# A change to a kernel

A Trainium2 kernel in Tile. Each change is traced through the code before it is run; then its result is given, and at the end why.

## The inputs

From the reference program:

~~~python
D_MODEL = 1024
BATCH = 1
SEQ = 512
DEPTH = 2
GRID_W = 64
CTX_LEN = 256
EPS = 1e-6
CONV_DIM = 512
CONV_K = 31
MLSTM_HEADS = 4
MLSTM_DIM = 1024
MLSTM_HEAD_DIM = MLSTM_DIM // MLSTM_HEADS
MLSTM_CHUNK = 64
M_INIT = -1e30
ATTN_HEADS = 8
ATTN_KV_HEADS = 2
ATTN_GROUP = ATTN_HEADS // ATTN_KV_HEADS
ATTN_HEAD_DIM = 64
ATTN_DIM = ATTN_HEADS * ATTN_HEAD_DIM
KV_DIM = ATTN_KV_HEADS * ATTN_HEAD_DIM
Q_BLOCK = 128
ROPE_THETA = 10000.0
D_FF = 2816
FFN_CONV_K = 3
N_BRANCH = 3
IN_SIZES = (2 * CONV_DIM, 3 * MLSTM_DIM, MLSTM_DIM, 4 * MLSTM_HEADS, ATTN_DIM, KV_DIM, KV_DIM, N_BRANCH * D_MODEL)
N_IN = sum(IN_SIZES)
kernel_name = "hybrid_conv_mlstm_gqa_prefix_dit_block"
_drawn_inputs = setup_inputs
def setup_inputs(seed: int = 0) -> dict:
    key = jax.random.key(seed)
    ks = jax.random.split(key, 32)
    f32 = jnp.float32
    D = D_MODEL
    L = DEPTH
    def nrm(i, shape, scale):
        return jax.random.normal(ks[i], shape, f32) * scale
    fb = jnp.linspace(3.0, 6.0, MLSTM_HEADS, dtype=f32)
    zh = jnp.zeros((MLSTM_HEADS,), f32)
    gate_base = jnp.concatenate([zh, fb, zh, fb])
    return {
        "x": nrm(0, (BATCH, SEQ, D), 1.0),
        "c": nrm(1, (BATCH, D), 1.0),
        "ctx": nrm(2, (BATCH, CTX_LEN, D), 1.0),
        "c_ctx": nrm(3, (D,), 1.0),
        "ada_w": nrm(4, (L, D, 6 * D), 0.5 * D ** -0.5),
        "ada_b": nrm(5, (L, 6 * D), 0.02),
        "norm1_w": 1.0 + nrm(6, (L, D), 0.02),
        "norm2_w": 1.0 + nrm(7, (L, D), 0.02),
        "w_in": nrm(8, (L, D, N_IN), D ** -0.5),
        "branch_gate_b": nrm(9, (L, N_BRANCH * D), 0.02),
        "conv_dw_w": nrm(10, (L, CONV_K, CONV_DIM), CONV_K ** -0.5),
        "conv_dw_b": nrm(11, (L, CONV_DIM), 0.02),
        "conv_ln_w": 1.0 + nrm(12, (L, CONV_DIM), 0.02),
        "conv_ln_b": nrm(13, (L, CONV_DIM), 0.02),
        "w_conv_out": nrm(14, (L, CONV_DIM, D), CONV_DIM ** -0.5),
        "mlstm_gate_b": gate_base + nrm(15, (L, 4 * MLSTM_HEADS), 0.1),
        "mlstm_norm_w": 1.0 + nrm(16, (L, MLSTM_DIM), 0.02),
        "w_mlstm_out": nrm(17, (L, MLSTM_DIM, D), MLSTM_DIM ** -0.5),
        "q_norm_w": 1.0 + nrm(18, (L, ATTN_HEAD_DIM), 0.02),
        "k_norm_w": 1.0 + nrm(19, (L, ATTN_HEAD_DIM), 0.02),
        "w_attn_out": nrm(20, (L, ATTN_DIM, D), ATTN_DIM ** -0.5),
        "w_out": nrm(21, (L, D, D), D ** -0.5),
        "ffn_w_up": nrm(22, (L, D, 2 * D_FF), D ** -0.5),
        "ffn_conv_w": nrm(23, (L, FFN_CONV_K, 2 * D_FF), FFN_CONV_K ** -0.5),
        "ffn_conv_b": nrm(24, (L, 2 * D_FF), 0.02),
        "ffn_w_down": nrm(25, (L, D_FF, D), D_FF ** -0.5),
    }
def setup_inputs(seed=0):
    import zlib
    import numpy as np
    out = dict(_drawn_inputs(seed))
    spreads = {}
    factors = {'norm1_w': 7.08,
     'norm2_w': 6.32,
     'branch_gate_b': 8.0,
     'conv_dw_b': 8.0,
     'conv_ln_w': 8.0,
     'conv_ln_b': 8.0,
     'mlstm_norm_w': 8.0,
     'q_norm_w': 8.0,
     'k_norm_w': 8.0,
     'ffn_conv_b': 6.809}
    for name, (base, spread) in spreads.items():
        noise = np.random.default_rng([zlib.crc32(name.encode()), seed]).standard_normal(out[name].shape)
        drawn = base * np.exp(spread * noise) if base else spread * noise
        out[name] = jnp.asarray(drawn.astype(out[name].dtype))
    for name, factor in factors.items():
        out[name] = (out[name] * factor).astype(out[name].dtype)
    return out
~~~

## The kernel

This version passes the check below. Parts that the changes do not touch are left out, as marked.

~~~python
from collections import deque
from contextlib import ExitStack
import numpy as np
import concourse.bass as bass
import concourse.tile as tile
from concourse import mybir
F32 = mybir.dt.float32
F32R = mybir.dt.float32r
AF = mybir.ActivationFunctionType
ALU = mybir.AluOpType
AX = mybir.AxisListType
PSUM = bass.MemoryType.PSUM
DRAM = bass.MemoryType.DRAM
D = 1024
KC = D // 128
L = 512
C = 256
T = L + C
DEPTH = 2
EPS = 1e-6
CONV = 512
TAPS = 31
HALF = TAPS // 2
NH = 4
HD = 256
AH = 8
DFF = 2816
NF = DFF // 128
GRID_W = 64
GP = HALF + L + HALF + C + HALF
CW = L + HALF + C
XO, CO = HALF, HALF + L + HALF
NEG = -1e30
O_CONV, O_Q, O_K, O_V, O_O = 0, 1024, 2048, 3072, 4096
O_G, O_AQ, O_AK, O_AV, O_BG = 5120, 5136, 5648, 5776, 5904
UNIT = 4
BLOCKS = (1400, 1368)
HEADS = [["c o0 o1 q v", "0:D1 2:S0 6:R0 9:S1 18:D2 22:V0 24:R1 26:S2 41:R2 44:V1 60:V2 60:D*"]] * 3 +     [["c o0 o1 b b x0", "0:D1 2:S0 6:R0 9:S1 18:D2 24:R1 26:S2 28:V0 40:R2 44:V1 52:s 56:V2"]]
HEADS1 = [["c o1 q v", "2:S0 4:D1 18:R0 25:S1 41:R1 42:V0 60:V1 60:D*"]] + [["c o0 o1 q v", "2:S0 4:D1 18:R0 25:S1 41:R1 42:V0 61:V1 61:D*"]] * 2 +     [["c o0 o1 b b x0", "2:S0 4:D1 15:R0 21:S1 35:R1 38:V0 51:V1 51:s"]]
COMMON = dict(
    gates=[(branch, m) for branch in (1, 0, 2) for m in range(KC)],
    rows_gap=4, mask_gap=2, prep=2)
OPT = [dict(COMMON, partial=2, score_gap=5, heads=HEADS, early=1, first_max=5, send_gap=2, norm_gap=8, first="G v",
            fgroups=[4, 4, 4, 4, 2, 4], skew=2,
            exp2=(0, 1, 2, 3, 4, 5), lo_pool=(0, 1, 2, 5),
            ylo="p", add="d", dve_lo=(0, 2, 4, 6)),
       dict(COMMON, partial=3, score_gap=4, heads=HEADS1, early=1, first_max=8, send_gap=3, norm_gap=11, first="Q g K o v",
            fgroups=[4, 3, 4, 4, 3, 4], skew=1,
            exp2=(0, 1, 2), lo_pool=(2, 5),
            ylo="d", add="p", dve_lo=(0, 1, 3, 5, 6, 7))]
ENGINES = {mybir.EngineType.PE, mybir.EngineType.DVE, mybir.EngineType.Activation, mybir.EngineType.Pool,
           mybir.EngineType.SP}
def span(a, n=128):
    return tuple(range(a, a + n))
def ffn_order(opt):
    out, waiting, i = [], None, 0
    groups = opt["fgroups"]
    for g, n in enumerate(groups):
        for j in range(n):
            if g < len(groups) - 1 and j == min(opt["skew"], n - 1) and waiting:
                out.append(waiting)
                waiting = None
            out.append(("up", i + j, 1))
        if waiting:
            out.append(waiting)
        waiting = ("down", i, n)
        i += n
    return out + [waiting]
PARS = dict(n1=(0, 8), adab=(8, 48), n2=(56, 8), cb=(64, 4), gb=(68, 1), qw=(69, 1), kw=(70, 1), fw0=(71, 66), fb0=(137, 22),
            bg=(159, 24), cw=(183, 124), lnw=(307, 4), lnb=(311, 4), mnw=(315, 8), fw1=(323, 66), fb1=(389, 22))
NPAR, NPRE, NHALF = 411, 56, 159
def layout(inp):
    f = {k: np.asarray(v) for k, v in inp.items()}
    x, ctx = f["x"][0], f["ctx"][0]
    arr = {}
    arr["xt"] = np.ascontiguousarray(np.concatenate([x, ctx], 0).T.reshape(KC, 128, T))
    cc = np.zeros((128, KC, 2), np.float32)
    cc[:, :, 0] = f["c"][0].reshape(KC, 128).T
    cc[:, :, 1] = f["c_ctx"].reshape(KC, 128).T
    arr["cc"] = cc
    arr["aw"] = np.ascontiguousarray(
        f["ada_w"].reshape(DEPTH, KC, 128, 6, 1024).transpose(0, 3, 1, 2, 4))
    par = np.zeros((DEPTH, 128, NPAR), np.float32)
    def put(l, name, a):
        o, n = PARS[name]
        par[l, :, o:o + n] = a
    for l in range(DEPTH):
        cols = lambda v: v.reshape(-1, 128).T
        put(l, "n1", cols(f["norm1_w"][l]))
        put(l, "n2", cols(f["norm2_w"][l]))
        put(l, "adab", cols(f["ada_b"][l]))
        put(l, "bg", cols(f["branch_gate_b"][l]))
        put(l, "cw", f["conv_dw_w"][l].reshape(TAPS, 4, 128).transpose(2, 1, 0).reshape(128, 124))
        put(l, "cb", cols(f["conv_dw_b"][l]))
        put(l, "lnw", cols(f["conv_ln_w"][l]))
        put(l, "lnb", cols(f["conv_ln_b"][l]))
        g = f["mlstm_gate_b"][l]
        gb = np.zeros((128, 1), np.float32)
        for i, p in ((0, 0), (1, 64), (2, 32), (3, 96)):
# ... lines 100 to 149 left out
RAW, PB, CB = 3, 4, 10
# ... lines 151 to 192 left out
class Filler:
    def __init__(self, each=None):
        self.queue, self.late, self.each = deque(), [], each
    def add(self, *works):
        self.queue.extend(works)
    def chain(self, work):
        n = next(work, None)
        if n is not None:
            self.late.append([n, work])
    def tick(self):
        due = []
        for w in self.late:
            w[0] -= 1
            if w[0] <= 0:
                due.append(w)
# ... lines 208 to 233 left out
def build(tc, A):
# ... lines 235 to 237 left out
    with ExitStack() as es:
        es.enter_context(tc.manual_schedule(engines=ENGINES))
        cp = es.enter_context(tc.tile_pool(name="cst", bufs=1))
        xp = es.enter_context(tc.tile_pool(name="xp", bufs=8))
        wp = es.enter_context(tc.tile_pool(name="wp", bufs=3))
        tp = es.enter_context(tc.tile_pool(name="tp", bufs=1))
# ... lines 244 to 246 left out
        class Two:
            def __init__(self):
                self.tiles = mm(512), mm(512)
            def __getitem__(self, at):
                p_, c_ = at
# ... lines 252 to 267 left out
        def alloc(tag, bufs, w, dt=F32):
            return tp.tile([128, w], dt, tag=tag, name=nm(tag), bufs=bufs)
        def big():
            return xp.tile([128, T], F32, tag="big", name=nm("big"))
        def t3(w=T):
            return alloc("t3", 3, w)
        def sg2():
            return alloc("sig", 2, T)
        def tb(dt=F32, w=T):
            return alloc("B", 8, w, dt)
        def tcc(dt=F32, w=T):
            return alloc("C", CB, w, dt)
        def tac(w, dt=F32):
            return alloc("AC", 4, w, dt)
        def tgl(w, dt=F32):
            return alloc("G", 2, w, dt)
# ... lines 284 to 306 left out
        for l in range(DEPTH):
            p_ = cp.tile([128, NPRE], F32, name=f"pre{l}")
            sp.dma_start(out=p_, in_=A["par"][l, :, 0:NPRE])
            pre.append(p_)
# ... lines 311 to 323 left out
        def layer_pars(l):
            p_ = tp.tile([128, NPAR - NPRE], F32, tag="par", name=nm("par"), bufs=1)
            sp.dma_start(out=p_, in_=A["par"][l, :, NPRE:NPAR])
            pars.append(p_)
# ... lines 328 to 340 left out
        def ada(l, vecs):
            order = [(vec, k) for vec in vecs for k in range(KC)]
            ahead = deque()
            def load():
                if order:
                    vec, k = order.pop(0)
                    ahead.append([ada_load(l, vec, k, j) for j in range(2)])
            for _ in range(AHEAD):
                load()
                yield
            for vec in vecs:
                acc = pv()
                for k in range(KC):
                    r = ahead.popleft()
                    for g in range(4):
                        pe.matmul(acc[32 * g:32 * g + 32, 0:256], cs[:, k, :], r[g // 2][:, g % 2 * 256:g % 2 * 256 + 256],
                                  start=(k == 0), stop=(k == KC - 1), tile_position=(0, 32 * g))
                    load()
                    yield
                yield from ada_end(l, vec, acc)
                yield
        def ada_end(l, vec, acc):
            rows = t3()[:, 0:256]
            copy(rows, acc[:, 0:256])
# ... lines 365 to 373 left out
        def ada_first():
            room = [tb] * 8 + [tcc] * 8 + [lambda w: tac(w)] * 4 + [lambda w: alloc("P", PB, w)] * 4 + \
                   [lambda w: tgl(w)] * 2 + [lambda w: alloc("sig", 2, w)] * 2 + [lambda w: alloc("rb", 2, w)] * 2 + \
# ... lines 377 to 380 left out
            def load(f, vec):
                rs = []
                for k in range(KC):
                    rs.append(next(room)(w=512))
                    sp.dma_start(out=rs[k], in_=A["aw"][0, vec, k, :, 512 * f:512 * f + 512])
                loaded.append(rs)
            def product(f, vec, rs):
                acc, row = pv(), t3()[:, 0:512] if vec else alloc("den", 1, 512)
                for k in range(KC):
                    c_ = 32 * (k % 4)
                    pe.matmul(acc[c_:c_ + 32, :], cs[:, k, :], rs[k][:, 0:512], start=(k < 4), stop=(k >= 4), tile_position=(0, c_))
                copy(row, acc)
                return f, vec, row
            def end(f, vec, row):
                tr = sm()
                for g in range(4):
                    pe.matmul(tr[:, 2 * g:2 * g + 2], row[:, 128 * g:128 * g + 128], pick, start=True, stop=True)
                o = vec * 8 + 4 * f
                dve.tensor_tensor(out=mods[0][:, o:o + 4, :], in0=tr[:, 0:8].rearrange("p (g s) -> p g s", s=2),
                                  in1=par(0, "adab", o, 4).rearrange("p (g o) -> p g o", o=1).to_broadcast([128, 4, 2]),
                                  op=ALU.add)
            for p_ in parts[:3]:
                load(*p_)
            W.load(RAW)
            load(*parts[3])
            yield
            a = product(*parts[0], loaded[0])
            b = product(*parts[1], loaded[1])
            end(*a)
            end(*b)
            yield
            a = product(*parts[2], loaded[2])
            yield
            b = product(*parts[3], loaded[3])
            end(*a)
            yield
            end(*b)
            yield
        def ada_dve(l, vec, streams=2):
            accs = [[alloc("P", PB, 512) for _ in range(2)] for _ in range(streams)]
            order = [(k, j) for k in range(KC) for j in range(2)]
            ahead = ada_load(l, vec, *order[0])
            yield
            for i, (k, j) in enumerate(order):
                r_, ahead = ahead, ada_load(l, vec, *order[i + 1]) if i + 1 < len(order) else None
                for q in range(streams):
                    a_ = accs[q][j]
                    if k == 0:
                        dve.tensor_scalar(out=a_, in0=r_, scalar1=cs[:, k, q:q + 1], scalar2=None, op0=ALU.mult)
                    else:
                        dve.scalar_tensor_tensor(out=a_, in0=r_, scalar=cs[:, k, q:q + 1], in1=a_, op0=ALU.mult, op1=ALU.add)
                yield
            acc = pv()
            for q in range(streams):
                for g in range(4):
                    pe.matmul(acc[32 * g:32 * g + 32, 0:256], unit[:, 1 - q:33 - q],
                              accs[q][g // 2][:, (g % 2) * 256:(g % 2) * 256 + 256],
                              start=(q == 0), stop=(q == streams - 1), tile_position=(0, 32 * g))
            yield from ada_end(l, vec, acc)
            yield
        pending = []
        def background(n=1):
            for _ in range(n):
                while pending:
                    try:
                        next(pending[0])
                        break
                    except StopIteration:
                        pending.pop(0)
        def background_all():
            while pending:
                background()
        X, XC = (0, L, 0), (L, C, 1)
        XA, XB = (0, L // 2, 0), (L // 2, L // 2, 0)
        def ones_sum(src, a, n):
            ps = sm()
            for i, s_ in enumerate(src):
                pe.matmul(ps[:, 0:n], one.to_broadcast([128, 128]), s_[:, a:a + n], start=(i == 0),
                          stop=(i == len(src) - 1))
            return ps
        def spread(src, w, row=0):
            r = sm()
            for g in range(4):
                pe.matmul(r[:, g * w:g * w + w], ident[:, 32 * g + row:32 * g + row + 1].to_broadcast([128, 128]), src[:, 0:w],
                          start=True, stop=True)
            return r
        def send_rows(out, src, w, row=0):
            for g in range(4):
                (sp, act)[g % 2].dma_start(out=out[:, g * w:g * w + w],
                             in_=src[32 * g + row:32 * g + row + 1, 0:w].rearrange("p (o n) -> p o n", o=1).to_broadcast([1, 128, w]))
        def row_sums(srcs, a, w):
            ps = sm()
            for i, s_ in enumerate(srcs):
                for g in range(4):
                    pe.matmul(ps[32 * g:32 * g + 32, 0:w], one.to_broadcast([128, 32]), s_[:, a + g * w:a + g * w + w],
                              start=(i == 0), stop=(i == len(srcs) - 1), tile_position=(0, 32 * g))
            return ps
        def rsqrt(out, sums, scale):
            act.activation(out=out, in_=sums, func=AF.Sqrt, scale=scale, bias=eps)
            dve.reciprocal(out, out)
        def rstd(srcs, a, n, cnt):
            w = n // 4
# ... lines 483 to 502 left out
        class Norm:
            def __init__(self, l, nw, sc0, sh0, opt):
                self.opt = opt
                self.l, self.sc0, self.sh0, self.nw = l, sc0, sh0, nw
                self.acc = alloc("rs", 2, T)
# ... lines 508 to 510 left out
            def square(self, k, x, seg):
                o, n, s = seg
                if k == 0:
                    act.activation(out=self.acc[:, o:o + n], in_=x[:, o:o + n], func=AF.Square)
# ... lines 515 to 517 left out
                if k < KC - 1:
                    dve.tensor_tensor(out=self.acc[:, o:o + n], in0=self.acc[:, o:o + n], in1=q[:, o:o + n], op=ALU.add)
                else:
                    self.last[seg] = q
            def scale_early(self, xs, every):
                ps, y, at = sm(), self.last[every][:, 0:T // 4], ((0, L // 4, 0), (L, C // 4, L // 4))
                for o, w, c_ in at:
                    for i, s_ in enumerate((self.acc, self.last[every])):
# ... lines 526 to 528 left out
                rsqrt(y, ps[:, 0:T // 4], 1.0 / D)
                r = mm(T)
                for o, w, c_ in at:
# ... lines 532 to 542 left out
            def parts(self):
                if self.amul is None:
                    self.factors()
                if not self.hs:
                    for k in range(KC):
                        self.hs.append((xp.tile([128, T], F32R, tag="hh", name=nm("hh")),
# ... lines 549 to 557 left out
            def block_parts(self, y, seg, k):
# ... lines 559 to 561 left out
                lo_part(hl[:, o:o + n], y, hh[:, o:o + n], dve if k in self.opt["dve_lo"] else pool)
# ... lines 563 to 569 left out
            def apply(self, xs, seg, n, each):
                self.parts()
                o, w = seg[0], seg[1] // 4
                ps = row_sums([self.acc, self.last[seg]], o, w)
                y = self.last[seg][:, o:o + w]
                rsqrt(y, ps[:, 0:w], 1.0 / D)
# ... lines 576 to 601 left out
            return [("w_in", k * 128, cols) for k in range(KC)]
        def split(src, w, make, eng=None):
            hi, lo = make(), make()
            for a, b in stretches(w):
                copy(hi[:, a:b], src[:, a:b])
                lo_part(lo[:, a:b], src[:, a:b], hi[:, a:b], eng)
            return hi, lo
        xscr = dp.tile([KC, 128, T], F32, name="xscr")
        xs = []
        for k in range(KC):
            t = big()
            sp.dma_start(out=t, in_=A["xt"][k])
            xs.append(t)
        norm = Norm(0, "n1", 8, 0, OPT[0])
        more = lambda u: alloc("P", PB, UNIT * 128)
        room = lambda: tac(UNIT * 128, F32R)
        W = Weights(nc, A["ws"], 0, wp, more, room)
        first = ada_first()
        next(first)
        layer = open_banks(0)
        for k in range(KC):
            norm.square(k, xs[k], (0, T, 0))
        norm.scale_early(xs, (0, T, 0))
        for f in range(2):
            next(first)
            norm.factors(4 * f, 4)
            for k in range(4 * f, 4 * f + 4):
                for seg in (X, XC):
                    norm.apply_scaled(xs, seg, [k])
                if k == 1:
                    next(first)
                elif k == 2:
                    next(first)
                elif k == 3:
                    W.split(RAW)
        fill = Filler()
        for l in range(DEPTH):
            opt = OPT[l]
            on = lambda name: dict(a=act, d=dve, p=pool)[opt[name]]
            wc = l < DEPTH - 1
            tq = T if wc else L
            if l:
                layer = open_banks(l)
            both, own = [X, XC], [X, XC] if wc else [X]
            layer_pars(l)
            if l:
                W = W.next
            if wc:
                W.next = Weights(nc, A["ws"], l + 1, wp, more, room)
            plans.append(W.blocks)
            hs = norm.hs
            if l == 0:
                pending.append(ada(0, (2, 4, 3, 5)))
            count = [0]
            taps = deque()
            def each():
                count[0] += 1
                if count[0] % 3 == 0:
                    background()
                if taps and count[0] % 2:
                    taps.popleft()()
            fill.each = each
            mx_ = {}
            gb = par(l, "gb")
            gate = [-1] * 128
            for i in range(4):
                gate[i] = O_G + i
                gate[32 + i] = O_G + 8 + i
                gate[64 + i] = O_G + 4 + i
                gate[96 + i] = O_G + 12 + i
            NB = T // 128
            bias = tp.tile([128, 8, 21], F32, tag="bias", name=nm("bias"))
            emt = tp.tile([128, T // 256, 128], F32, tag="emt", name=nm("emt"))
            rdram = dp.tile([36, T], F32, name=f"rows{l}")
            offs, o = {}, 0
            for d in range(1, NB):
                offs[d] = o
                o += NB - d
            R = slice(0, 36)
            def mgates(gp):
                def rows(back):
                    out = []
                    for (no, n), so in (((0, L), C), ((L, C), 0)):
                        nat = slice(no, no + n)
                        if back:
                            nat = slice(no + n - 1, no - 1 if no else None, -1)
                        out.append((nat, slice(so, so + n)))
                    return out
                dirs = [(slice(0, 32), nat, sc) for nat, sc in rows(False)]
                dirs += [(slice(32, 36), nat, sc) for nat, sc in rows(True)]
                li, z, e, u, ln, lf, ms, g = [tcc() for _ in range(8)]
                for a, b in stretches(T):
                    act.activation(out=z[R, a:b], in_=gp[64:100, a:b], func=AF.Identity, bias=gb[64:100])
                for P_, nat, sc in dirs:
                    act.activation(out=li[P_, sc], in_=gp[P_, nat], func=AF.Identity, bias=gb[P_])
                act.activation(out=e[R, :], in_=z[R, :], func=AF.Abs)
                act.activation(out=e[R, :], in_=e[R, :], func=AF.Exp, scale=-1.0)
                rm = sg2()
                pool.memset(rm[R, :], 1.0)
                pool.memset(rm[R, :].rearrange("p (b n) -> p b n", n=128)[:, :, 0:1], 0.0)
                pool.memset(emt, 1.0)
                yield 6
                dve.tensor_scalar(out=u[R, :], in0=e[R, :], scalar1=1.0, scalar2=None, op0=ALU.add)
                dve.scalar_tensor_tensor(out=e[R, :], in0=u[R, :], scalar=1.0, in1=e[R, :], op0=ALU.subtract,
                                         op1=ALU.subtract)
# ... lines 707 to 746 left out
                for dr in range(2):
                    for i in range(2):
                        g_ = 32 * (2 * dr + i)
                        act.activation(out=emt[g_:g_ + NH], func=AF.Exp,
                                       in_=em[32 * dr:32 * dr + NH, :].rearrange("p (b q n) -> p b q n", q=2, n=128)[:, :, i, :])
# ... lines 752 to 775 left out
            def qk_part(h, i):
                w, sts = (tq, own) if i < 2 else (T, both)
                def done(ps):
                    qk_of.setdefault(h, []).append(split(ps, w, lambda: tb(F32R)))
                return proj(w_in(span((O_Q, O_K)[i // 2] + h * HD + i % 2 * 128)), hs, sts, done)
            def v_proj(h):
# ... lines 782 to 794 left out
                for i in range(2):
                    vh.append(tcc(F32R))
                    vl.append(tcc(F32R))
# ... lines 798 to 807 left out
            def conv(i):
                half = []
                yield from proj(w_in(span(O_CONV + i * 128)), hs, own, half.append)
                yield from proj(w_in(span(O_CONV + CONV + i * 128)), hs, own, lambda pg: conv_in(i, half[0], pg))
            def conv_in(i, pa, pg):
                sg = sg2()
# ... lines 814 to 832 left out
                taps.extend([lambda j=j: tap(j) for j in range(TAPS)])
                cacc.append(a)
            sigs = {}
            def o_gate(h, j):
                def done(ps):
                    t = alloc("rs", 2, T)
# ... lines 839 to 842 left out
            gates = iter(opt["gates"])
            def bgate():
                g = next(gates)
                def done(ps):
                    t = sg2()
# ... lines 848 to 850 left out
                return proj(w_in(span(O_BG + g[0] * D + g[1] * 128)), hs, own, done)
            rope = []
            def qk_norm(ps, sts, nw, t):
# ... lines 854 to 865 left out
                while len(rope) < 2:
                    rope.append(alloc("rb", 2, 512))
# ... lines 868 to 876 left out
            def chunk(c_):
                def done(ps):
                    ocs[c_] = tgl(T) if c_ < 2 else tb() if c_ == 2 else alloc("rs", 2, T)
                    fill.chain(qk_norm(ps, own, par(l, "qw"), ocs[c_]))
                return proj(w_in(span(O_AQ + c_ * 64, 64) + span(O_AQ + (c_ + 4) * 64, 64)), hs, own, done)
            groups = ([(4, 1)] if wc else []) + [(0, 0), (2, 0)]
            def decay(h, grp, pieces):
                b0, s = grp
                qs = slice(b0 * 128, b0 * 128 + 256)
                rb = alloc("rb", 2, 512)
                for dr in range(2):
                    act.dma_start(out=rb[:, dr * 256:dr * 256 + 256],
                                  in_=rdram[h + 32 * dr:h + 32 * dr + 1, qs].to_broadcast([128, 256]))
                yield opt["rows_gap"]
                if s == 0:
                    full = [2, 3] if b0 == 0 else [0, 1]
                    for c_ in range(2):
                        t = tcc()
                        pieces.append((4 + c_, t, 0, 0, 512, 0))
                        pieces.append((full[c_], t, 512, 256 if b0 == 0 else 0, 256, 512))
                t = tcc()
                pieces.append((b0, t, 0, 0, 384, 0))
                pieces.append((b0 + 1, t, 384, 128, 384, 512))
                for masked in (False, True):
                    if masked:
                        pool.tensor_tensor(out=rb.rearrange("p (d q n) -> p d q n", d=2, q=2),
                                           in0=rb.rearrange("p (d q n) -> p d q n", d=2, q=2),
                                           in1=cst[:, 128:384].rearrange("p (d o n) -> p d o n", d=2, o=1)
                                           .to_broadcast([128, 2, 2, 128]), op=ALU.add)
                        yield opt["mask_gap"]
                    for key, t, off, a0, w, _ in pieces:
                        for x in range(w // 128):
                            c0 = a0 + x * 128
                            dr, qb = c0 // 256, b0 + (c0 % 256) // 128
                            if (qb == key) == masked:
                                act.activation(out=t[:, off + x * 128:off + x * 128 + 128], in_=rb[:, c0:c0 + 128],
                                               func=AF.Exp, bias=bcol(dr, h, key, qb))
            def scores(grp, q, k, pieces, pair):
                b0, s = grp
                qs = slice(b0 * 128, b0 * 128 + 256)
                ps = sm()
                for n_, (key, t, off, a0, w, _) in enumerate(pieces[2 * pair:2 * pair + 2]):
                    sc = ps[:, n_ * 256:n_ * 256 + 256]
                    ksl = slice(key * 128, key * 128 + 128)
                    for dd in range(2):
                        (kh, kl), (qh, ql) = k[dd], q[dd]
                        for i, (a_, b_) in enumerate(((kh, qh), (kh, ql), (kl, qh))):
                            pe.matmul(sc, a_[:, ksl], b_[:, qs], start=(n_ == 0 and dd == 0 and i == 0),
                                      stop=(dd == 1 and i == 2), skip_group_check=True)
                for n_, (key, t, off, a0, w, _) in enumerate(pieces[2 * pair:2 * pair + 2]):
                    sc = ps[:, n_ * 256:n_ * 256 + 256]
                    if w == 512:
                        v_ = t[:, off:off + 512].rearrange("p (a n) -> p a n", a=2)
                        dve.scalar_tensor_tensor(out=v_, in0=sc.rearrange("p (o n) -> p o n", o=1).to_broadcast([128, 2, 256]),
                                                 scalar=1.0 / 16, in1=v_, op0=ALU.mult, op1=ALU.mult)
                        continue
                    x = a0
                    while x < a0 + w:
                        n = min(a0 + w, (x // 256 + 1) * 256) - x
                        dst = t[:, off + x - a0:off + x - a0 + n]
                        dve.scalar_tensor_tensor(out=dst, in0=sc[:, x % 256:x % 256 + n], scalar=1.0 / 16, in1=dst,
                                                 op0=ALU.mult, op1=ALU.mult)
                        x += n
            def denominators(grp, pieces):
                acc = alloc("den", 1, 512)
                add = lambda out, a, b: dve.tensor_tensor(out=out, in0=a, in1=b, op=ALU.add)
                if grp[1] == 0:
                    (_, t0, *_), (_, t1, *_) = pieces[0], pieces[2]
                    add(acc, t0[:, 0:512], t1[:, 0:512])
                    for key, t, off, a0, w, _ in (pieces[1], pieces[3], pieces[4], pieces[5]):
                        add(acc[:, a0:a0 + w], acc[:, a0:a0 + w], t[:, off:off + w])
                else:
                    t = pieces[0][1]
                    dve.tensor_copy(acc[:, 0:128], t[:, 0:128])
                    dve.tensor_copy(acc[:, 384:512], t[:, 384 + 256:768])
                    add(acc[:, 128:384], t[:, 128:384], t[:, 384:640])
                return acc
            def normalise(h, i, pieces, acc):
                b0 = groups[i][0]
                parts[h, i] = []
                dps = row_sums([acc], 0, 128)
                dn = alloc("rd", 2, 128)
                dve.tensor_tensor(out=dn, in0=dps[:, 0:128], in1=emt[:, b0 // 2, :], op=ALU.max)
                dve.scalar_tensor_tensor(out=dn, in0=dps[:, 0:128], scalar=-1.0, in1=dn, op0=ALU.mult, op1=ALU.max)
                dve.reciprocal(dn, dn)
                yield opt["send_gap"]
                send_rows(acc, dn, 128, h)
                yield opt["norm_gap"]
                for key, t, off, a0, w, mo in pieces:
                    dve.tensor_tensor(out=t[:, off:off + w], in0=t[:, off:off + w], in1=acc[:, a0:a0 + w], op=ALU.mult)
                    if w == 512:
                        pool.tensor_tensor(out=t[:, 0:256], in0=t[:, 0:256], in1=t[:, 256:512], op=ALU.add)
                    elif w == 384:
                        a_, b_ = t[:, off:off + 128], t[:, off + 256:off + 384]
                        pool.tensor_tensor(out=a_ if mo == 0 else b_, in0=a_, in1=b_, op=ALU.add)
                    parts[h, i].append([key, t[:, mo:mo + 256]])
                yield 2
                weight_parts(parts[h, i][:PB])
            def weight_parts(some):
                for part in some:
                    part.append(alloc("P", PB, 512, F32R))
                    copy(part[2][:, 0:256], part[1])
                for _, src, p_ in some:
                    lo_part(p_[:, 256:512], src, p_[:, 0:256])
            def apply_v(ps, parts, ki, v):
                vh, vl = v
                key, _, p_ = parts[ki]
                ph, pl = p_[:, 0:256], p_[:, 256:512]
                for dd in range(2):
                    vo = (key % 3) * 256 + dd * 128
                    for i, (v_, b_) in enumerate(((vh, ph), (vh, pl), (vl, ph))):
                        pe.matmul(ps[:, dd * 256:dd * 256 + 256], v_[key // 3][:, vo:vo + 128], b_,
                                  start=(ki == 0 and i == 0 and dd == 0), stop=(ki == len(parts) - 1 and i == 2),
                                  skip_group_check=True)
            og, ogs = [], {}
            def head_squares(ht, o, n):
                sq = [t3(), t3()]
                for dd in range(2):
                    act.activation(out=sq[dd][:, o:o + n], in_=ht[dd][:, o:o + n], func=AF.Square)
                dve.tensor_tensor(out=sq[0][:, o:o + n], in0=sq[0][:, o:o + n], in1=sq[1][:, o:o + n], op=ALU.add)
                return sq
            def head_apply(h, ht, o, n, r):
                for dd in range(2):
                    dve.scalar_tensor_tensor(out=ht[dd][:, o:o + n], in0=ht[dd][:, o:o + n], scalar=par(l, "mnw", 2 * h + dd),
                                             in1=r, op0=ALU.mult, op1=ALU.mult)
                    gated(ht[dd][:, o:o + n], ht[dd][:, o:o + n], sigs[h, dd][:, o:o + n])
            def head_norm(h, ht):
                sq = head_squares(ht, 0, tq)
                yield 4
                w = tq // 4
                ps = row_sums([sq[0]], 0, w)
                y = sq[0][:, 0:w]
                rsqrt(y, ps[:, 0:w], 1.0 / HD)
                r = sq[1][:, 0:tq]
                yield opt["send_gap"]
                send_rows(r, y, w)
                yield opt["norm_gap"]
                head_apply(h, ht, 0, tq, r)
            def group_norm(h, ht, o, n):
                sq = head_squares(ht, o, n)
                yield 2
                w = n // 4
                ps = row_sums([sq[0]], o, w)
                y = sq[0][:, o:o + w]
                rsqrt(y, ps[:, 0:w], 1.0 / HD)
                yield 3
                head_apply(h, ht, o, n, spread(y, w)[:, 0:n])
                normed.append(o)
                for dd in range(2) if len(normed) == len(groups) else ():
                    splits(2 * h + dd, 0, tq)
            normed = []
            def splits(i, o, n):
                if i not in ogs:
                    ogs[i] = tb(F32R), tcc(F32R)
                hi, lo = ogs[i]
                copy(hi[:, o:o + n], og[i][:, o:o + n])
                lo_part(lo[:, o:o + n], og[i][:, o:o + n], hi[:, o:o + n])
            pieces, accs, parts, qks, hts = {}, {}, {}, {}, {}
            def head_step(h, what, i):
                at = h, i
                if what == "D":
                    pieces[at] = []
                    yield from decay(h, groups[i], pieces[at])
                elif what == "S":
                    q, k = qk_of[h][0:2], qk_of[h][2:4]
                    for pair in range(len(pieces[at]) // 2):
                        scores(groups[i], q, k, pieces[at], pair)
                        if pair < len(pieces[at]) // 2 - 1:
                            yield opt["score_gap"]
                    accs[at] = denominators(groups[i], pieces[at])
                elif what == "R":
                    yield from normalise(h, i, pieces.pop(at), accs.pop(at))
                elif what == "V":
                    ps, ps_parts = pv(), parts.pop(at)
                    for ki in range(len(ps_parts)):
                        if ki:
                            yield 1
                        apply_v(ps, ps_parts, ki, v_of[h])
                        if ki + PB < len(ps_parts):
                            weight_parts([ps_parts[ki + PB]])
                    if h not in hts:
                        hts[h] = [big(), big()]
                        og.extend(hts[h])
                    o = groups[i][0] * 128
                    for dd in range(2):
                        copy(hts[h][dd][:, o:o + 256], ps[:, dd * 256:dd * 256 + 256])
                    if h == NH - 1:
                        fill.chain(group_norm(h, hts[h], o, 256))
                    elif i == len(groups) - 1:
                        fill.chain(head_norm(h, hts[h]))
                elif what == "s":
                    for j in range(2 * NH - 2):
                        splits(j, 0, tq)
                        yield 1
            def head(h):
                adds, steps = opt["heads"][h]
                for what in adds.split():
                    if what == "c":
                        fill.add(conv(h))
                    elif what[0] == "o":
                        fill.add(o_gate(h, int(what[1])))
                    elif what[0] == "x":
                        fill.add(chunk(int(what[1])))
                    elif what == "b":
                        fill.add(bgate())
                    elif what == "q":
                        fill.add(*[qk_part(h + 1, i) for i in range(4)])
                    elif what == "v":
                        fill.add(v_proj(h + 1))
                pos = 0
                for step in steps.split():
                    at, what = step.split(":")
                    fill.run(int(at) - pos)
                    pos = int(at)
                    if what == "D*":
                        for i in range(opt["early"]):
                            fill.chain(head_step(h + 1, "D", i))
                    else:
                        fill.chain(head_step(h, what[0], int(what[1:] or 0)))
            g_ = proj(w_in(tuple(gate)), hs, both, lambda ps: fill.chain(mgates(ps)))
            for what in opt["first"].split():
                if what == "g":
                    fill.add(g_)
                elif what == "G":
                    fill.add(abreast(g_, qk_part(0, 0)), *[qk_part(0, i) for i in range(1, 4)])
                elif what in "qQK":
                    fill.add(*[qk_part(0, i) for i in dict(q=range(4), Q=(0, 1), K=(2, 3))[what]])
# ... lines 1104 to 1112 left out
            for i in range(opt["early"]):
                fill.chain(head_step(0, "D", i))
            fill.drain()
            for h in range(NH):
# ... lines 1117 to 1125 left out
            def conv_norm():
                while taps:
                    yield 1
                s01, q01 = alloc("rs", 2, T), alloc("rs", 2, T)
# ... lines 1130 to 1154 left out
            og_ = [mlstm_out(m) for m in range(opt["partial"])]
# ... lines 1156 to 1168 left out
            def key_parts():
                yield from qk_norm(mx_.pop("kp"), both, par(l, "kw"), kn)
                yield 2
                for v_ in range(2):
# ... lines 1173 to 1178 left out
                    o0 = 64 - 64 * v_
                    pool.memset(b[oth, :].bitcast(F32), 0.0)
                    pool.memset(b[o0:o0 + 4, :].bitcast(F32), 1.0)
                    ks_.append(a)
                    kr.append(b)
# ... lines 1184 to 1189 left out
            def values():
                def done(ps):
                    for a, b in stretches(T):
                        copy(av[:, a:b], ps[:, a:b])
                    vt.extend([tb(F32R).rearrange("p (b n) -> p b n", n=192) for _ in range(3)])
# ... lines 1195 to 1221 left out
            heads, ready = {}, set()
            def prepare(i):
                v_, qn = i % 2, ocs[i // 2]
                own_, oth = slice(64 * v_, 64 * v_ + 64), slice(64 - 64 * v_, 128 - 64 * v_)
                o0 = 64 - 64 * v_
# ... lines 1227 to 1231 left out
                heads[i] = q1, q2
                mx = tp.tile([128, 8], F32, tag="mx", name=nm("mx"), bufs=2)
                mc = tp.tile([128, 8], F32, tag="mc", name=nm("mc"), bufs=2)
                yield opt["first_max"]
                for o, n, s in own:
                    q0, nb = o // 128, n // 128
                    for to, keys_, per in ((mx, slice(0, L), banks[1] // L), (mc, slice(L, T), banks[1] // C)):
# ... lines 1239 to 1243 left out
                        for qb in range(q0, q0 + nb, per):
# ... lines 1245 to 1250 left out
                            if keys_.start == 0 or qb + per < q0 + nb:
                                yield opt["prep"]
# ... lines 1253 to 1257 left out
                    dve.scalar_tensor_tensor(
                        out=q2[o0:o0 + nb, o:o + n].rearrange("p (i n) -> p i n", i=nb),
# ... lines 1260 to 1266 left out
            def conv_parts():
                for i in range(4):
# ... lines 1269 to 1277 left out
                    ys.append((tac(T, F32R), tcc(F32R)))
# ... lines 1279 to 1300 left out
            def attend(j):
                i, qo, n_q, b, ki, _ = items[j]
                assert i in ready
                v_, (q1, q2) = i % 2, heads[i]
# ... lines 1305 to 1308 left out
                ph, pl = alloc("P", PB, 512, F32R), alloc("P", PB, 512, F32R)
                if ki in opt["exp2"]:
# ... lines 1311 to 1313 left out
                if ki not in opt["exp2"]:
                    dve.tensor_copy(ph[:, 0:n_q], p_[:, 0:n_q])
                lo_part(pl[:, 0:n_q], p_[:, 0:n_q], ph[:, 0:n_q], pool if ki in opt["lo_pool"] else dve)
                ps_[j] = ph, pl
            def weigh(j):
# ... lines 1319 to 1328 left out
                if last:
                    rc, w = alloc("den", 1, 512), n_q // 2
# ... lines 1331 to 1333 left out
                    for x, at in enumerate((oth, own_)):
                        dve.tensor_tensor(out=oc[own_, qo + x * w:qo + x * w + w], in0=o_[own_, x * w:x * w + w],
                                          in1=rc[at, 0:w], op=ALU.mult)
# ... lines 1337 to 1350 left out
            for c_ in range(4):
# ... lines 1352 to 1354 left out
                ao.append((hi, lo))
            fill.drain()
            ms_ = []
            for m in range(KC):
# ... lines 1359 to 1365 left out
                ms_.append((hi, lo))
            xs = []
            for m in range(KC):
                t = big()
                sp.dma_start(out=t[:, 0:tq], in_=(A["xt"] if l == 0 else xscr)[m][:, 0:tq])
                xs.append(t)
            segs = [X, XC] if wc else [XA, XB]
            norm = Norm(l, "n2", 32, 24, opt)
# ... lines 1374 to 1400 left out
            if l + 1 < DEPTH:
                pending += [ada_dve(l + 1, i, 1 if i > 1 else 2) for i in (1, 0, 2, 4, 3, 5)]
# ... lines 1403 to 1432 left out
            def up(i):
                u = []
                yield from proj(up_cols(i, 0), hs, own, lambda ps: u.append(conv3(i, 0, ps)))
# ... lines 1436 to 1451 left out
            for kind, i0, n_g in ffn_order(opt):
# ... lines 1453 to 1472 left out
                else:
                    norm = Norm(l + 1, "n1", 8, 0, OPT[l + 1])
# ... lines 1475 to 1489 left out
def kernel(**inputs):
# ... lines 1491 to 1502 left out
    return np.ascontiguousarray(got.reshape(D, L).T).reshape(1, L, D)
~~~

## The check

Each version is built for the chip and then run in the instruction-level simulator with its race detector on. The run must end, and the outputs must be finite and agree with the reference within bounds. A version can fail by a data race, a semaphore race, a deadlock, NaN or inf, wrong values, a read of memory that it has not written, or a refusal by the build. The simulator fills memory that was never written with NaN and refuses most reads of bytes that still belong to an earlier tile. Tile gives a tile its slot at its first write; tiles of one tag take their slots in the order in which the code first writes them, while other ready work may be reordered; a deadlock over slots is found when the kernel is built.

## Change 1, to the kernel above

~~~diff
--- before.py
+++ after.py
@@ -651,7 +651,7 @@
             plans.append(W.blocks)
             hs = norm.hs
             if l == 0:
-                pending.append(ada(0, (2, 4, 3, 5)))
+                pending.extend([ada_dve(0, i) for i in (2, 4, 3, 5)])
             count = [0]
             taps = deque()
             def each():
~~~

### Trace

1. The single hunk replaces one `ada(0, (2, 4, 3, 5))` generator in `pending` at l == 0 with four `ada_dve(0, i)` generators for the same vecs. `ada` holds one `pv()` bank per vec and streams weights into PE. `ada_dve` takes four tiles of tag "P" (bufs `PB` = 4, 512 columns), uses `ada_load` tiles, the DVE, and one `pv()` bank at the end, then calls the same `ada_end`.

2. Are names and shapes legal? `ada_dve(l, vec, streams=2)` uses `cs[:, k, q:q + 1]` as a per-partition scalar with q = 0, 1. `cs` feeds `ada_first` earlier, so it is filled. `accs[q][g // 2][:, (g % 2) * 256:...]` covers 2 x 512 columns in four 256-column strips, and `acc[32 * g:32 * g + 32, 0:256]` fits a 2 KiB bank. The adab columns lie at 8..55, inside `NPRE` = 56. The tail `ada_end(l, vec, acc)` is shared with `ada`. Nothing is illegal here.

3. Does the PSUM accumulation hold? Each g writes its own 32-partition quadrant, with `start=(q == 0)` and `stop=(q == 1)`. The Trainium skill's PSUM page says `start`-style clearing covers the bank times the quadrants written, so g = 1 does not clear g = 0. This closes as sound.

4. Lifetime of the P tiles. The first write is `dve.tensor_scalar(out=a_, ...)` at k == 0. For j = 0 that takes two slots (q = 0, 1); after one yield, j = 1 takes the other two. Trips i = 2..15 update them, one yield each. The last read is the group of `pe.matmul(... accs[q][g // 2] ...)` after the sixteenth trip. All four slots of "P" are therefore held over about 14 to 15 background steps.

5. How far apart are those steps in the code? `each` calls `background()` only when `count[0] % 3 == 0`, one `next` per call. If `each` fires once per unit of filler work (its caller is not printed), the four slots stay held for over 40 units. Four generators of roughly 18 or more steps need over 70 steps, or more than 210 units. The heads span about 60 units each, four of them.

6. Who else uses "P" in layer 0? `weight_parts` runs `part.append(alloc("P", PB, 512, F32R))` then `copy(part[2][:, 0:256], part[1])`. `normalise` calls it with `parts[h, i][:PB]`, four tiles at once for a group with six pieces. `attend` allocates two more per item. The `more` room of `Weights` is also "P", but its use is left out.

7. Do the two overlap? In `HEADS`, head 0 has "6:R0", and with `send_gap=2`, `norm_gap=8` and a further 2, `weight_parts` comes near unit 18; V0 is at 22. R1 at 24 and R2 at 41 follow, and each head repeats this. Between the last read of one `ada_dve` and the first write of the next lie only a few background steps (`ada_end`, the final yield, the initial load yield), about a dozen units. A dozen `weight_parts` calls over the four heads cannot all fall into such gaps, and V extends each use by further units.

8. Run a collision. `ada_dve` has written accs[0][0], [1][0], [0][1], [1][1]: slots 0 to 3 are full. `weight_parts` then writes four new tiles; each must have a slot. A slot frees only after the final PE matmuls of `ada_dve`, which appear later in the code.

9. Could a later release still arrive? `tc.manual_schedule(engines=ENGINES)` names all five engines, which suggests code order on each queue. The `copy` waits; the following `lo_part` waits on it; `apply_v` matmuls on PE read `p_` and stand before the `ada_dve` matmuls. Those stand behind them on PE and need DVE trips still to come. Slot waits for PE matmul, which waits for the copy: a cycle. Even with other ready work moved about, the next question is the reverse nesting.

10. Reverse nesting: with a group's four P parts held for V, the next `ada_dve` would need slots, while `weight_parts([ps_parts[ki + PB]])` needs two more for parts 4 and 5. Tiles of one tag are first written in code order, so accs can seize freed slots ahead of parts 4 and 5, which again wait on accs' end.

11. Was this hazard present before? `ada` touches no "P" tile; it holds `acc = pv()` and load tiles. The other `ada_dve` use is appended after `norm = Norm(l, "n2", ...)`, after the heads and attention are past, where the printed FFN code allocates no "P".

12. Weighing: operands, PSUM flags and value layout stand up. Exclusive hold of all four "P" slots across interleaved head work makes a slot cycle, which the build should report before any run. Unseen lines (the `Filler` ticks) leave the exact position open, yet the overlap is hard to avoid. The forecast is a deadlock.

Verdict before the run: it deadlocks (chance of passing: 4 in 100).

### Result

The version deadlocked.

~~~text
DeadlockException: Deadlock detected!
Tile P_178_1340 (needed by I-1341, InstActivation from kernel.py::293) is waiting for a slot of tag 'P' of pool 'tp' (bufs=4); all of that tag's slots are held by P_166_1242, P_167_1243, P_168_1244, P_169_1245.
If the tiles on a line above must be live at the same time, raise bufs= for their tag or give some of them another tag.
  line 1498, in kernel: with tile.TileContext(nc, schedule_with_timeline_sim=True) as tc:
~~~

## Trying a fix

Steps 4 and 8 found the hold: P_166 to P_169 are the four `accs`, filling `bufs=4`, and P_178 waits to be written by I-1341. Whether line 293's caller is `weight_parts` or `Weights` through `more` is left out. A repair must give layer 0's sums another tag; "big" is likely idle there, since `hts` claims it two per head.

~~~diff
--- before.py
+++ after.py
@@ -417,6 +417,6 @@
             end(*b)
             yield
-        def ada_dve(l, vec, streams=2):
-            accs = [[alloc("P", PB, 512) for _ in range(2)] for _ in range(streams)]
+        def ada_dve(l, vec, streams=2, make=lambda: alloc("P", PB, 512)):
+            accs = [[make() for _ in range(2)] for _ in range(streams)]
             order = [(k, j) for k in range(KC) for j in range(2)]
             ahead = ada_load(l, vec, *order[0])
@@ -652,5 +652,5 @@
             hs = norm.hs
             if l == 0:
-                pending.extend([ada_dve(0, i) for i in (2, 4, 3, 5)])
+                pending.extend([ada_dve(0, i, make=lambda: big()[:, 0:512]) for i in (2, 4, 3, 5)])
             count = [0]
             taps = deque()
@@ -1070,4 +1070,6 @@
                         yield 1
             def head(h):
+                if l == 0 and h == 2:
+                    background_all()
                 adds, steps = opt["heads"][h]
                 for what in adds.split():
~~~

Layer 0 no longer puts its sums in "P". Of the eight "big" slots, heads 0 and 1 take four for `hts` and the sums four more. `background_all()` ends the sums before head 2 takes its pair, so the count never passes eight, and no SBUF is added. Layer 1's sums keep "P". The risks are a left-out holder of "big" in these heads, and the drained work meeting `t3` or `pv` slots still held by a chain. Chance of passing: 77 in 100.

The patched version deadlocked.

~~~text
DeadlockException: Deadlock detected!
Tile big_298_2723 (needed by I-2724, InstDMACopy from kernel.py::338) is waiting for a slot of tag 'big' of pool 'xp' (bufs=8); all of that tag's slots are held by big_188_1446, big_189_1447, big_248_2189, big_249_2190, big_250_2191, big_251_2192, big_292_2688, big_293_2689.
If the tiles on a line above must be live at the same time, raise bufs= for their tag or give some of them another tag.
  line 1500, in kernel: with tile.TileContext(nc, schedule_with_timeline_sim=True) as tc:
~~~

### A second try, on top of the first

The first fault is gone, but the first patch fell short: its count of "big" left out the weight loads. I-2724 is an InstDMACopy at line 338, likely in left-out `ada_load`, whose tile big_298 needs a slot too. By the pairing of their numbers, the holders are likely the pairs `hts[0]` (188, 189) and `hts[1]` (292, 293) and the four `accs` (248 to 251): 2 + 2 + 4 = 8. `ada_dve` keeps `r_` while it loads `ahead`, so it needs 4 + 2 slots. The sums wait for the load, and the load for a slot that sums or heads free only later. Beside `ada_dve` only one head's pair fits: 6 + 2 = 8. The sums must end before head 1's V0, so `background_all()` belongs at the start of head 1.

~~~diff
--- before.py
+++ after.py
@@ -1070,5 +1070,5 @@
                         yield 1
             def head(h):
-                if l == 0 and h == 2:
+                if l == 0 and h == 1:
                     background_all()
                 adds, steps = opt["heads"][h]
~~~

With the drain at head 1, the peak is four sums, two loads and `hts[0]`: exactly eight. When `hts[1]` is written, no sum or load of layer 0 remains. The run already passed head 0 with that layout. `ada_dve` takes a `pv()` bank at its end; the original `ada` held one beside V as well. Left are a left-out claim on "big" or on `t3`, and a fault hidden behind this one. Chance of passing: 82 in 100.

The patched version passed the check.

The passing run confirms that both slot waits are gone; the patched version was not run on a chip. The patch cures the fault and keeps all four vecs on the DVE, but what is left of them at head 1 is issued in one block, which gives up its interleaving with heads 1 and 2. That "big" was "likely idle" was a guess, and it was false: the second message shows a DMA copy that needs a "big" tile. Who made the loads and held each slot rests on left-out lines. The first try's "the count never passes eight" was false as a count of the demand: with eight slots held, that copy asks for a ninth. Its "A repair must give layer 0's sums another tag" was too strong, since the first message also offers a larger `bufs`, which was not tried. "The run already passed head 0" speaks of the build's ordering; nothing had been simulated then.

## Why change 1 failed

One slot rule decides this. The messages show its first half: a new tile whose tag has all `bufs` slots held waits for a release. The second half is read from the order of the code: the wait never ends when that release depends on work that itself waits for the new tile's write.

Before the change `ada` protected these lines: its sums lie in a `pv()` bank, and its printed body allocates no "P" tile.

The second wait is the same rule on "big". A load tile lives from its DMA until the last DVE read of it, so a generator's demand is its sums plus its loads, to be added to the head output tiles that are already written and still to be read.

On a chip. The build stops while the instructions are being ordered, so no program exists and nothing reaches a chip.

On a chip. The build stops while the instructions are being ordered, so no program exists and nothing reaches a chip.

The trace in hindsight. The forecast was right. Steps 4 and 8 decided it. Step 9's cycle through PE and DVE is a likely reading, since the message prints only the slot wait.

Step 4 counts "P" alone. The weight tiles of `ada_load`, which step 1 names, are never counted; the first try missed them too, and its message shows a load waiting on "big".

Step 11 holds for layer 0, but with DEPTH 2 layer 1's heads still follow, and the printed lines do not show whether the layer-1 generators have ended by then. The patched version leaves their sums in "P" and passes.

Steps 5, 7 and 12 rested on the left-out `Filler` lines for the spacing; the result settles that an overlap occurs, not the unit counts. Step 7 is false in "each head repeats this": the last entry of `HEADS` has V0 at 28 and R2 at 40. Step 8's four new tiles do not fit R0 of layer 0, whose group (4, 1) has two pieces and so asks for two tiles; four are asked for at R1 and R2. With all slots full, two already have to wait. The `Weights` use of "P" in step 6 stays open. Step 10's reverse nesting was not run.

To carry over. When background work that is advanced step by step is swapped for a version with its own pool tiles, count the slots it holds between first write and last read, its load tiles included, against every foreground request for the same tag in the same phase. A count above `bufs` is only a wait where the release does not depend on the write that waits; where it does, it is a deadlock.
